# A change to a kernel

A Trainium2 kernel in raw Bass. Each change is traced through the code before it is run; then its result is given, and at the end why.

## The inputs

From the reference program:

~~~python
D_MODEL = 1024
BATCH = 1
SEQ = 256
DEPTH = 2
N_MIXERS = 2
N_POOL_GROUPS = 4
POOL_GROUP = D_MODEL // N_POOL_GROUPS
POOL_WINDOWS = (2, 4, 8, 16)
N_HEADS = 16
QK_NOPE = 64
QK_ROPE = 32
V_HEAD = 64
Q_LORA = D_MODEL // 4
KV_LORA = D_MODEL // 8
ROPE_THETA = 10000.0
D_FF = 11 * D_MODEL // 4
Q_BLOCK = 128
EPS = 1e-6
N_MOD = 9
N_POOL_LAYERS = (DEPTH + 1) // 2
N_MLA_LAYERS = DEPTH // 2
ATTN_SCALE = (QK_NOPE + QK_ROPE) ** -0.5
DEPTH_2 = 1
N_HEADS_A = 8
N_KV_HEADS_A = 2
HEAD_DIM_A = 64
IDX_HEADS = 8
IDX_DIM = 64
TOPK_MAX = 256
CONV_CH = 512
CONV_WIDTH = 31
N_MEM = 256
MEM_HEADS = 4
MEM_HEAD_DIM = 128
N_BRANCHES = 3
N_GROUPS = 4
EXPERTS_PER_GROUP = 8
N_EXPERTS = N_GROUPS * EXPERTS_PER_GROUP
TOP_K_INNER = 2
D_FF_EXPERT = 256
IN_COLS = sum(SPLIT_SIZES)
_drawn_inputs = setup_inputs
def setup_inputs(seed=0):
    out = dict(first_inputs(seed))
    for name, value in second_inputs(seed + 1).items():
        if name != "x":
            out[name + "_2"] = value
    return out
def setup_inputs(seed=0):
    import zlib
    import numpy as np
    out = dict(_drawn_inputs(seed))
    spreads = {}
    factors = {'pool_b': 2.883,
     'mla_q_norm': 4.269,
     'g_mix_2': 3.305,
     'b_gate_2': 8.0,
     'g_qa_2': 8.0,
     'g_ka_2': 8.0,
     'g_idx_k_2': 5.437,
     'conv_b_2': 8.0,
     'ln_g_2': 15.05,
     'ln_b_2': 37.712,
     'g_mem_2': 8.0,
     'g_qm_2': 8.0,
     'g_km_2': 8.0,
     'b_rg_2': 64.0,
     'b_re_2': 58.167,
     'g_ffn_2': 7.681}
    for name, (base, spread) in spreads.items():
        noise = np.random.default_rng([zlib.crc32(name.encode()), seed]).standard_normal(out[name].shape)
        drawn = base * np.exp(spread * noise) if base else spread * noise
        out[name] = __import__('jax').numpy.asarray(drawn.astype(out[name].dtype))
    for name, factor in factors.items():
        out[name] = (out[name] * factor).astype(out[name].dtype)
    return out
~~~

## The kernel

This version passes the check below. Parts that the changes do not touch are left out, as marked.

~~~python
from contextlib import ExitStack
import numpy as np
import concourse.bass as bass
from concourse import mybir
F32 = mybir.dt.float32
F32R = mybir.dt.float32r
ACT = mybir.ActivationFunctionType
ALU = mybir.AluOpType
AX_X = mybir.AxisListType.X
P = 128
T = 2
S = 256
D = 1024
KD = D // P
# ... lines 15 to 26 left out
CONVW = 31
# ... lines 28 to 30 left out
class Queues:
    NAMES = ("tensor", "vector", "scalar", "gpsimd", "sync")
# ... lines 33 to 40 left out
        self.last, self.seen = {}, {}
# ... lines 42 to 44 left out
    def wait(self, waits):
# ... lines 46 to 51 left out
        for w in waits:
            if w.value > self.seen.get(w.sem.name, 0):
# ... lines 54 to 58 left out
    def put(self, name, fn, waits, own=True):
# ... lines 60 to 62 left out
        if own and name in self.last and name != "tensor":
            waits.append(self.last[name])
        value = self.values[name].get(index) if self.values else None
        tok = Tok(name, index, self.sems[name], value)
        self.last[name] = tok
# ... lines 68 to 86 left out
def build(nc, I, out_ap):
    ctx = ExitStack()
    with ctx:
        def sb(name, shape, dt=F32):
            return ctx.enter_context(nc.sbuf_tensor(name, shape, dt))
# ... lines 92 to 96 left out
        Q = Queues({n: sem(f"done_{n}") for n in Queues.NAMES})
        def pe(fn, *w):
            return Q.put("tensor", fn, w)
        def dve(fn, *w, own=True):
            return Q.put("vector", fn, w, own)
        def act(fn, *w, own=True):
            return Q.put("scalar", fn, w, own)
        def pool(fn, *w, own=True):
            return Q.put("gpsimd", fn, w, own)
        PS = ctx.enter_context(nc.psum_tensor("banks", [P, 8, 512], F32))
        PB = [PS[:, i, :] for i in range(8)]
        YB = [[0, 1], [2, 3]]
        AB = [4, 5]
        raw = [sb(f"raw{i}", [P, CHUNK]) for i in range(NRAW)]
        uh = [sb(f"uh{i}", [P, UNIT], F32R) for i in range(NUNIT)]
        ul = [sb(f"ul{i}", [P, UNIT], F32R) for i in range(NUNIT)]
        ident = sb("ident", [P, P])
        x = sb("x", [P, T, D])
        hh = sb("hh", [P, KD, S], F32R)
        hl = sb("hl", [P, KD, S], F32R)
        Gs = sb("Gs", [P, 3, D])
        G = [Gs[:, i, :] for i in range(3)]
        bh = sb("bh", [P, 4, S], F32R)
        bl = sb("bl", [P, 4, S], F32R)
        gT_h = [bh[:, 2 * i:2 * i + 2, :] for i in range(2)]
        gT_l = [bl[:, 2 * i:2 * i + 2, :] for i in range(2)]
        sg = sb("sg", [P, T, 256])
        ug = [sb(f"ug{i}", [P, T, 256]) for i in range(2)]
        full = sb("full", [P, 2, 512])
        ab = sb("ab", [P, 6, 2, KD])
        ngc = sb("ngc", [P, 96])
        cc = sb("cc", [P, 48])
        sc = sb("sc", [P, KD])
        st = sb("st", [P, 280])
        comb = Gs[:, 0, 0:64].rearrange("p (t n) -> p t n", t=T)
# ... lines 132 to 138 stand in the diff
            def arena(*shape):
                n = int(np.prod(shape))
                a = AR[:, at[0]:at[0] + n]
                at[0] += n
                assert at[0] <= ARENA, at[0]
                if len(shape) == 2:
                    a = a.rearrange("p (a b) -> p a b", b=shape[1])
                elif len(shape) == 3:
                    a = a.rearrange("p (a b c) -> p a b c", b=shape[1], c=shape[2])
                return a
            chunks = []
            def plan_rows(key, w, k0, kk, c0, n, conv=True):
                v = w.rearrange("(k p) n -> p k n", p=P)[:, k0:k0 + kk, c0:c0 + n]
                chunks.append((key, [(v, kk, n, 0)], kk, n, conv))
            def plan_block(key, w, c0, n, K=KD):
# ... lines 154 to 163 left out
            def plan_ada(i, j):
                w = I["ada_w"][i]
                for k0 in (0, 4):
                    plan_rows(("ada", i, j), w, k0, 4, j * 512, 512, conv=False)
# ... lines 168 to 222 left out
            def pump():
                while nxt[0] < len(chunks) and (nxt[0] < NRAW or nxt[0] - NRAW in chunk_rel):
                    m = nxt[0]
                    key, pcs, kk, n, conv = chunks[m]
# ... lines 227 to 229 left out
                    for v, k_, n_, c0 in pcs:
                        w = v.shape[-1]
                        base += 16
                        tok = Q.dma("sync", lambda e, d=slot[:, :, c0:c0 + w], v=v: e.dma_start(d, v), waits,
# ... lines 234 to 246 left out
            def convert(u):
                m, h, kk, n = units[u]
# ... lines 249 to 268 left out
            later, rate, spent, after_unit = [], [1.5], [0.0], [lambda: None]
# ... lines 270 to 275 left out
            def flush(mark=None):
                while later and not (mark is not None and mark in done_marks):
                    later.pop(0)[1]()
                spent[0] = 0.0
            done_marks = set()
            def put_off(weight, fn):
                later.append((weight, fn))
            def put_mark(mark):
                later.append((0.0, lambda: done_marks.add(mark)))
            def take_unit(key):
# ... lines 286 to 291 left out
                m, h, kk, n = units[u]
# ... lines 293 to 302 left out
            def take_raw(key):
                m = cpos[0]
                k, pcs, kk, n, conv = chunks[m]
                assert k[:len(key)] == key and not conv, (k, key)
                cpos[0] += 1
                return m, raw[m % NRAW][:, 0:kk * n].rearrange("p (k n) -> p k n", n=n), dma_tok[m]
            def give_raw(m, tok):
                chunk_rel[m] = [tok]
                pump()
            def linear(key, K, lhi, llo, lt, banks, first=True, last=True, mid=None):
                k = 0
                tok = None
                while k < K:
                    u, hi, lo, kk, n, ut = take_unit(key)
# ... lines 317 to 319 left out
                    for t in range(T):
                        for j in range(kk):
                            for c in range((n + 511) // 512):
# ... lines 323 to 327 left out
                                s1 = last and k + j == K - 1
# ... lines 329 to 334 left out
                    k += kk
                    step(rate[0])
                    after_unit[0]()
                ahead(upos[0] - 1)
                return tok
            loads = [0]
            def load(dst, src, *w, q="gpsimd"):
# ... lines 342 to 348 stand in the diff
            l2 = []
            r0 = 0
            where = {}
            for nm, rows in (("c", 8), ("mla_q_norm", 2), ("mla_kv_norm", 1), ("g_mix_2", 8), ("conv_b_2", 4),
                             ("ln_g_2", 4), ("ln_b_2", 4), ("g_mem_2", 8), ("g_ffn_2", 8)):
                l2.append(load(stk2[r0:r0 + rows, :], I[nm].rearrange("a (k p) -> (a k) p", p=P), q="scalar"))
                where[nm] = r0
                r0 += rows
            t_n = load(stk1, I["norm_g"].rearrange("i m (k p) -> (i m k) p", p=P), q="scalar")
            t_x = [load(x[:, t, :], I["x"][0, t * P:(t + 1) * P, :], q="scalar") for t in range(T)]
            def col(nm, k):
                return cc[:, where[nm] + k:where[nm] + k + 1]
            tp = pe(lambda e: e.transpose(PB[7][:, 0:r0], stk2[0:r0, :], ident[0:r0, 0:r0]), t_id, l2)
            t_cc = dve(lambda e: e.tensor_copy(cc[:, 0:r0], PB[7][:, 0:r0]), tp)
            t_sc = act(lambda e: e.activation(sc[:, :], cc[:, 0:8], ACT.Silu), t_cc)
            tp = pe(lambda e: e.transpose(PB[6][:, 0:96], stk1, ident[0:96, 0:96]), t_n)
            t_ng = dve(lambda e: e.tensor_copy(ngc[:, :], PB[6][:, 0:96]), tp)
            free[7] = [t_cc]
            free[6] = [t_ng]
            def bcast_row(src, n):
                return src.to_broadcast([P, n])
            g_tok, g_done = {}, {}
            def load_G(s, *w):
                i, m = s // 3, s % 3
                src = I["norm_g"][i, 2 * m + 1:2 * m + 2, :]
                g_tok[s] = load(G[s % 3][:, :], src.to_broadcast([P, D]), *w)
            load_G(0)
            load_G(1)
            load_G(2, t_ng, t_cc)
            t_ab = load(adab[0:36, :], I["ada_b"].rearrange("i (j n) -> (i j) n", n=512), q="scalar")
# ... lines 379 to 399 stand in the diff
                        gc = ngc[:, i * 48 + (s % 3) * 16 + half * 4:i * 48 + (s % 3) * 16 + half * 4 + 4]
# ... lines 401 to 447 stand in the diff
                tv = dve(lambda e: e.tensor_scalar(v, ss, 1.0 / n, EPS, ALU.mult, ALU.add), w)
                ts = act(lambda e: e.activation(r, v, ACT.Sqrt), tv)
                dve(lambda e: e.reciprocal(r, r), ts)
                dve(lambda e: e.tensor_tensor(a, r, r, ALU.mult))
                dve(lambda e: e.tensor_tensor(a, a, v, ALU.mult))
                dve(lambda e: e.tensor_scalar(a, a, -0.5, 1.5, ALU.mult, ALU.add))
# ... lines 454 to 460 stand in the diff
                toks = []
                for k0 in range(0, K, 2):
                    b = RB[rb[0] % 4]
                    rb[0] += 1
                    nk = min(2, K - k0)
                    for k in range(nk):
                        for t in range(T):
                            tp = pe(lambda e, k=k, t=t, b=b: e.transpose(
                                PB[b][:, k * S + t * P:k * S + (t + 1) * P], src(t, k0 + k), ident[:, :]),
                                waits, free[b], t_id)
                    ps = PB[b][:, 0:nk * S].rearrange("p (k n) -> p k n", n=S)
                    H, L = (dst_h[:, k0:k0 + nk, :], dst_l[:, k0:k0 + nk, :]) if dst_h is not None else (None, None)
                    fl = full[:, (k0 // 2) % 2, 0:nk * S].rearrange("p (k n) -> p k n", n=S)
                    if scale is None:
                        th = act(lambda e: e.activation(H, ps, ACT.Copy), tp, wdst)
                        tl = dve(lambda e: e.tensor_tensor(L, ps, H.bitcast(F32), ALU.subtract), th)
                        fr = [th, tl]
                    elif func is None:
                        if keep is not None:
                            fl = keep[:, k0:k0 + nk, :]
# ... lines 481 to 487 stand in the diff
                            free[b] = fr
                            continue
                        th = act(lambda e: e.activation(H, fl, ACT.Copy), tf)
                        tl = dve(lambda e: e.tensor_tensor(L, fl, H.bitcast(F32), ALU.subtract), th)
                    else:
                        for k in range(nk):
                            sc_, bi_ = scale(k0 + k), bias(k0 + k)
                            tf = act(lambda e: e.activation(fl[:, k, :], ps[:, k, :], func, bias=bi_, scale=sc_),
                                     tp, wdst)
                        th = act(lambda e: e.activation(H, fl, ACT.Copy))
# ... lines 498 to 502 left out
            def prenorm(waits=(), src=None, dst=None):
                src = x if src is None else src
                dst = xn if dst is None else dst
                for t in range(T):
                    ta = row_squares(st[:, 4 + t:5 + t], src[:, t, :], waits[t:t + 1] if len(waits) == T else waits)
                rstd(st[:, 6:8], st[:, 4:6], D, ta)
                for t in range(T):
                    tk = dve(lambda e: e.tensor_scalar(dst[:, t, :], src[:, t, :], st[:, 6 + t:7 + t], None,
# ... lines 511 to 515 left out
            def pre(s, keep=None, split=True):
                wd = [Q.last["tensor"]]
                flush()
                tk = prenorm(x_tok)
                toks = to_T(rows_xn, KD, hh if split else None, hl, scale=lambda k: ab[:, s, 0, k:k + 1],
                            bias=lambda k: ab[:, s, 1, k:k + 1],
                            keep=keep, waits=[tk], wdst=wd + ab_tok[s])
                last_pe_xn[:] = [Q.last["tensor"]]
                return toks
            def post(s, src, weight, waits, psum=True):
# ... lines 526 to 529 left out
                if psum:
                    t0 = row_squares(st[:, 4:5], src(0), waits)
# ... lines 532 to 534 left out
                else:
                    for t in range(T):
                        t1 = row_squares(st[:, 4 + t:5 + t], src(t), waits)
# ... lines 538 to 554 left out
            def ffn_like(nb, kin, kout, toks, between, combine=None):
                def spread(b):
                    i = b % 2
                    for f in range(2):
                        for t in range(T):
                            tp = pe(lambda e, f=f, t=t: e.transpose(
# ... lines 561 to 579 left out
                for b in range(nb):
                    i = b % 2
                    tok = linear(kin(b), KD, lh, ll, toks, [[AB[0]], [AB[1]]], mid=(lambda b=b: spread(b - 1)) if b else None)
                    for t in range(T):
                        ta = act(lambda e, t=t: e.activation(sg[:, t, :], PB[AB[t]][:, 0:256], ACT.Silu), tok, ff["sg"])
                        if combine is None:
                            td = dve(lambda e, t=t: e.tensor_tensor(ug[i][:, t, :], sg[:, t, :], PB[AB[t]][:, 256:512],
                                                                   ALU.mult), ta, ff["ugfree"][i])
                        else:
                            td = dve(lambda e, t=t: e.scalar_tensor_tensor(
# ... lines 590 to 621 left out
            t_rc = load(rc, I["rc_c"].rearrange("g n -> (g n)").unsqueeze(0).to_broadcast([P, 4 * S])
                        .rearrange("p (g n) -> p g n", n=S))
            t_pb = load(pbb, I["pool_b"].rearrange("a g n -> a (g n)").to_broadcast([P, D]))
            t_ps = load(psb, I["pool_scale"].to_broadcast([P, D]))
# ... lines 626 to 629 left out
            t_mem = load(mrow, I["mem_2"][0].rearrange("(t p) n -> p t n", p=P), x_tok)
            pre(1, keep=hp[:, :, 8:264], split=False)
            tk = prenorm([t_mem], mrow, mrow)
            mtoks = to_T(lambda t, k: mrow[:, t, k * P:(k + 1) * P], KD, hh, hl,
                         scale=lambda k: col("g_mem_2", k), waits=[tk], wdst=[Q.last["tensor"]])
            mtr = [Q.last["tensor"]]
            zt = []
            for g in range(4):
                src = hp[:, 2 * g:2 * g + 2, :]
                n = 272
                for m in range(g + 1):
                    sh = 1 << m
                    n -= sh
                    dst = (sA, sB)[m % 2]
                    dve(lambda e, dst=dst, src=src, n=n, sh=sh: e.tensor_tensor(
                        dst[:, :, 0:n], src[:, :, 0:n], src[:, :, sh:sh + n], ALU.add))
                    src = dst
                o = 8 - (1 << g)
                z = zT[:, 2 * g:2 * g + 2, :]
                dve(lambda e, z=z, src=src, o=o, g=g: e.tensor_tensor(
                    z, src[:, :, o:o + S], rc[:, g:g + 1, :].to_broadcast([P, 2, S]), ALU.mult), t_rc, mtr)
                zt.append(dve(lambda e, z=z, g=g: e.tensor_tensor(z, z, hp[:, 2 * g:2 * g + 2, 8:264], ALU.subtract)))
            tok = linear(("kv",), KD, lh, ll, mtoks, [[4], [5]])
            tok2 = linear(("kv",), KD, lh, ll, mtoks, [[0], [2]])
            for t in range(T):
                tk = act(lambda e: e.activation(KM[:, t, :], PB[4 + t], ACT.Copy), tok)
                free[4 + t] = [tk]
# ... lines 657 to 663 stand in the diff
                    b = YB[t][g // 2]
                    for k in range(2):
                        tp = pe(lambda e, g=g, t=t, k=k, b=b: e.matmul(
                            PB[b][:, (g % 2) * 256:(g % 2) * 256 + 256], zT[:, 2 * g + k, t * P:(t + 1) * P],
                            w[:, 2 * g + k, :], start=(k == 0), stop=(k == 1)), zt[g], dt, free[b])
            give_raw(m, tp)
            for t in range(T):
                for h in range(2):
                    b = YB[t][h]
                    o = yp[:, t, h * 512:(h + 1) * 512]
                    td = dve(lambda e, o=o, b=b, h=h: e.tensor_tensor(o, PB[b][:, :], pbb[:, h * 512:(h + 1) * 512],
                                                                     ALU.add), tp, t_pb)
# ... lines 676 to 682 stand in the diff
                x1, x2 = v[:, :, 0:half], v[:, :, half:2 * half]
                c = cos.unsqueeze(1).to_broadcast([P, nh, half])
                s = sin.unsqueeze(1).to_broadcast([P, nh, half])
                a, b = tmp[0], tmp[1]
                a = a[:, 0:nh * half].rearrange("p (h d) -> p h d", d=half)
                b = b[:, 0:nh * half].rearrange("p (h d) -> p h d", d=half)
# ... lines 689 to 693 left out
                return dve(lambda e: e.tensor_tensor(x2, x2, b, ALU.add))
            def attention(nh, hd, vd, qrow, krow, kshare, vrow, orow, scale, tq, bufs, mask=None, extra=None):
# ... lines 696 to 699 left out
                sums = st[:, 64:64 + 2 * nh]
                result = []
                cp = {}
                def zero(h):
                    i = h % 2
                    for t in range(T):
                        pe(lambda e, t=t: e.transpose(PB[6][0:hd, t * P:(t + 1) * P], qrow(h, t), ident[:, :]),
                           tq, free[6])
                    for t in range(T):
                        tp = pe(lambda e, t=t: e.transpose(PB[6][0:hd, S + t * P:S + (t + 1) * P], krow(h // kshare, t),
                                                           ident[:, :]))
                    tc = act(lambda e: e.activation(qk[i][0:hd, :], PB[6][0:hd, :], ACT.Copy), tp, fq[i])
                    free[6] = [tc]
                    cp[h] = tc
                def one(h):
                    i = h % 2
                    b = AB[i]
                    tc = cp[h]
                    for t in range(T):
                        ts = pe(lambda e, t=t: e.matmul(PB[b][:, t * S:(t + 1) * S], qk[i][0:hd, t * P:(t + 1) * P],
                                                        qk[i][0:hd, S:2 * S], start=True, stop=True), tc, free[b])
                    fq[i] = [ts]
                    if mask is not None:
                        sv = sm[i].rearrange("p (t n) -> p t n", n=S)
                        tm = dve(lambda e: e.tensor_tensor(sv, PB[b][:, :].rearrange("p (t n) -> p t n", n=S), mask,
                                                           ALU.add), ts)
                        free[b] = [tm]
                    else:
                        sv = PB[b][:, :].rearrange("p (t n) -> p t n", n=S)
                    m2 = mx[:, 2 * i:2 * i + 2]
                    dve(lambda e: e.tensor_reduce(m2, sv, AX_X, ALU.max), ts)
                    tm = dve(lambda e: e.tensor_scalar(m2, m2, -scale, None, ALU.mult))
                    for t in range(T):
                        te = act(lambda e, t=t: e.activation(pr[i][:, t * S:(t + 1) * S], sv[:, t, :], ACT.Exp,
                                                             bias=m2[:, t:t + 1], scale=scale,
                                                             accum_out=sums[:, 2 * h + t:2 * h + t + 1]), tm, fp[i])
                    if mask is None:
                        free[b] = [te]
                    ex[h] = te
                def two(h):
                    i = h % 2
                    for c in range(2):
                        for t in range(T):
                            tp = pe(lambda e, c=c, t=t: e.transpose(
# ... lines 744 to 806 left out
            for t in range(T):
                td = dve(lambda e, t=t: e.tensor_copy(lat[:, t, :], PB[AB[t]][:, 0:416]), tok)
                free[AB[t]] = [td]
                for c, (a, n) in enumerate(((0, 256), (256, 128))):
                    ts = act(lambda e, t=t, c=c, a=a, n=n: e.activation(
                        full[:, 1, 0:n], lat[:, t, a:a + n], ACT.Square,
                        accum_out=st[:, 10 + 2 * c + t:11 + 2 * c + t]), td)
# ... lines 814 to 819 left out
            for k in range(3):
                b = 6 if k < 2 else 7
                for t in range(T):
                    tp = pe(lambda e, k=k, t=t, b=b: e.transpose(
                        PB[b][:, (k % 2) * S + t * P:(k % 2) * S + (t + 1) * P], lat[:, t, k * P:(k + 1) * P],
                        ident[:, :]), td, free[b])
                dst = cqT[:, k, :] if k < 2 else ckT
# ... lines 827 to 831 left out
            for k in range(2):
                m, w, dt = take_raw(("uq",))
                for t in range(T):
                    for c in range(3):
                        tp = pe(lambda e, k=k, t=t, c=c, w=w: e.matmul(
# ... lines 837 to 851 left out
            for nm, tgt in (("mla_w_uk", 0), ("mla_w_uv", 1)):
                m, w, dt = take_raw((nm,))
                for t in range(T):
                    for c in range(2):
                        b = YB[t][c]
                        tp = pe(lambda e, t=t, c=c, w=w, b=b: e.matmul(
                            PB[b][:, :], ckT[:, t * P:(t + 1) * P], w[:, 0, c * 512:(c + 1) * 512],
                            start=True, stop=True), dt, tc, free[b])
                        if tgt == 0:
                            tk = act(lambda e, t=t, c=c, b=b: e.activation(
                                krv[:, t, 8 * c:8 * c + 8, 0:64], PB[b][:, :].rearrange("p (h d) -> p h d", d=64),
                                ACT.Copy), tp)
                        else:
                            tk = act(lambda e, t=t, c=c, b=b: e.activation(vr[:, t, c * 512:(c + 1) * 512], PB[b][:, :],
                                                                          ACT.Copy), tp)
                        free[b] = [tk]
                give_raw(m, tp)
            for t in range(T):
                rope(lat[:, t, 384:416].rearrange("p (h d) -> p h d", h=1), T, 1, 16, ropeC[:, 0, t, :], ropeC[:, 1, t, :],
                     tmpA, t_rp)
                dve(lambda e, t=t: e.tensor_copy(krv[:, t, :, 64:96],
                                                 lat[:, t, 384:416].unsqueeze(1).to_broadcast([P, 16, 32])))
                tk2 = rope(qrv[:, t, :, 64:96], T, 16, 16, ropeC[:, 0, t, :], ropeC[:, 1, t, :], tmpA, ta)
            att = attention(16, 96, 64, lambda h, t: qrv[:, t, h, :], lambda h, t: krv[:, t, h, :], 1,
                           lambda c, h: vr[:, c, h * 64:(h + 1) * 64],
                           lambda t: orow_a[:, t, :].rearrange("p (h d) -> p h d", d=64),
                           96 ** -0.5, [tk, tk2], (qk, pr, pT, None, st[:, 96:100]))
            flush()
            wd = [Q.last["tensor"]]
            toks = to_T(lambda t, k: orow_a[:, t, k * P:(k + 1) * P], KD, hh, hl,
                        waits=att, wdst=wd)
            tok = linear(("mo",), KD, lh, ll, toks, YB)
# ... lines 884 to 886 left out
            QK = arena(T, 19, 64)
            V = arena(T, 128)
            QM = arena(T, 4, 128)
            wi = arena(T, 8)
            gqk = arena(3, 64)
            gqm = arena(2, 128)
            rp32 = arena(2, T, 32)
            cw = arena(4, CONVW)
            uT = arena(4, 286)
            mask = arena(T, S)
# ... lines 897 to 903 stand in the diff
            yc = G[0].rearrange("p (k n) -> p k n", n=S)
            ht = G[2]
            qk = [flat2(ug[0][:, :, :]), flat2(ug[1][:, :, :])]
            pT = [ht[:, 0:512], ht[:, 512:1024]]
            KMv = KM.rearrange("p t (h d) -> p t h d", d=P)
            base = list(x_tok)
            tgn = [load(gqk[:, i:i + 1, :], I[nm].unsqueeze(0).to_broadcast([P, 1, 64]), base)
                   for i, nm in enumerate(("g_qa_2", "g_ka_2", "g_idx_k_2"))]
            tgn += [load(gqm[:, i, :], I[nm].to_broadcast([P, 128]), base) for i, nm in enumerate(("g_qm_2", "g_km_2"))]
            t_rp = load(rp32, I["rope32_c"].rearrange("p (a t d) -> p a t d", a=2, t=2), base)
            t_cm = load(mask, I["cap_c"].rearrange("p (t n) -> p t n", n=S), base)
            cwr = om[0:CONVW, 0, :]
            t_bg = load(adab[0:6, :], I["b_gate_2"].rearrange("a (j n) -> (a j) n", n=512), base)
            tk = prenorm(x_tok)
            toks = to_T(rows_xn, KD, hh, hl, scale=lambda k: col("g_mix_2", k), waits=[tk], wdst=[Q.last["tensor"]])
            t_cw = load(cwr, I["conv_w_2"][0].rearrange("j a n -> j (a n)"), Q.last["tensor"])
            tz = dve(lambda e: e.memset(uT[:, :, 0:30], 0.0), base)
            def norm_steps(v, nh, hd, gains, waits):
                ss, rr = st[:, 20:20 + 2 * nh], st[:, 42:42 + 2 * nh]
                def squares(t):
                    tmp = ht[:, 0:nh * hd].rearrange("p (h d) -> p h d", d=hd)
                    dve(lambda e: e.tensor_tensor(tmp, v(t), v(t), ALU.mult), waits)
                    dve(lambda e: e.tensor_reduce(ss[:, t * nh:(t + 1) * nh], tmp, AX_X, ALU.add))
                def scaled(t):
                    dve(lambda e: e.tensor_tensor(v(t), v(t), rr[:, t * nh:(t + 1) * nh].unsqueeze(2)
                                                  .to_broadcast([P, nh, hd]), ALU.mult))
                def gained(t, a, n, g):
                    dve(lambda e: e.tensor_tensor(v(t)[:, a:a + n, :], v(t)[:, a:a + n, :],
                                                  g.to_broadcast([P, n, hd]), ALU.mult), tgn)
                for t in range(T):
                    put_off(nh * hd * 2.1e-3, lambda t=t: squares(t))
                put_off(1.5, lambda: rstd(rr, ss, hd))
                for t in range(T):
                    put_off(nh * hd * 1.1e-3, lambda t=t: scaled(t))
# ... lines 938 to 948 left out
            def ix_copy(h):
                i = h % 2
                src = (lambda t: QK[:, t, 10, :]) if h < 0 else (lambda t: QK[:, t, 11 + h, :])
                dst = pr[0][0:64, 0:S] if h < 0 else qk[i][0:64, 0:S]
                for t in range(T):
                    tp = pe(lambda e: e.transpose(PB[6][0:64, t * P:(t + 1) * P], src(t), ident[:, :]),
# ... lines 955 to 957 left out
            def ix_score(h):
# ... lines 959 to 964 left out
                ta = act(lambda e: e.activation(pT[h % 2], PB[b], ACT.Relu, scale=0.125), ts, ix.get(("d", h - 2)),
                         Q.last["vector"] if h < 2 else [])
                free[b] = [ta]
                for t in range(T):
# ... lines 969 to 971 left out
                    else:
                        td = dve(lambda e: e.scalar_tensor_tensor(
                            score[:, t, :], rl[:, t, :], wi[:, t, h:h + 1], score[:, t, :], ALU.mult, ALU.add), ta)
                ix["d", h] = td
            def index_steps():
                put_off(0.0, lambda: ix_copy(-1))
                for h in range(9):
# ... lines 979 to 983 left out
                    put_off(0.8, go)
                put_off(0.6, lambda: dve(lambda e: e.tensor_tensor(score, score, mask, ALU.min), t_cm))
                for r in range(8):
                    for t in range(T):
                        def mark(t=t):
                            m8 = st[:, 260 + 8 * t:268 + 8 * t]
                            dve(lambda e: e.max(m8, score[:, t, :]))
                            dve(lambda e: e.match_replace(score[:, t, :], m8, score[:, t, :], MARK))
                        put_off(0.8, mark)
                def to_mask():
                    dve(lambda e: e.tensor_scalar(score, score, MARK, None, ALU.is_equal))
                    dve(lambda e: e.scalar_tensor_tensor(mask, mask, 0.0, score, ALU.is_gt, ALU.mult))
                    ix["mask"] = dve(lambda e: e.tensor_scalar(mask, mask, -1.0, -NEG, ALU.add, ALU.mult))
# ... lines 997 to 1007 stand in the diff
            fill = []
            def filler(n):
                for _ in range(n):
                    if fill:
                        conv_done[0] = conv_taps(*fill.pop(0))
            conv_done = [None]
# ... lines 1014 to 1018 left out
            def conv_transposes():
                for k in range(4):
                    tp = pe(lambda e: e.transpose(PB[7][:, k * 32:k * 32 + CONVW], cwr[:, k * P:(k + 1) * P],
                                                  ident[0:CONVW, 0:CONVW]), t_cw, free[7])
                tc = dve(lambda e: e.tensor_copy(cw, PB[7][:, 0:128].rearrange("p (k j) -> p k j", j=32)[:, :, 0:CONVW]),
                         tp)
                free[7] = [tc]
                tcw = tc
                for k0 in (0, 2):
                    b = 6 if k0 else 5
                    for k in range(2):
                        for t in range(T):
                            tp = pe(lambda e: e.transpose(
                                PB[b][:, k * S + t * P:k * S + (t + 1) * P], ca[:, t, (k0 + k) * P:(k0 + k + 1) * P],
                                ident[:, :]), t_u, free[b])
                    tc = act(lambda e: e.activation(
# ... lines 1035 to 1049 stand in the diff
                    src = PB[b]
                    if n_ == 0:
                        tk = act(lambda e: e.activation(ca[:, t, :], src, ACT.Copy), tok)
                    elif n_ == 1:
                        tk = act(lambda e: e.activation(full[:, t, :], src, ACT.Sigmoid), tok)
                        t_u = dve(lambda e: e.tensor_tensor(ca[:, t, :], ca[:, t, :], full[:, t, :], ALU.mult), tk)
                    elif n_ == 2:
                        act(lambda e: e.activation(QK[:, t, 10, :], src[:, 0:64], ACT.Copy), tok, base)
                        tk = act(lambda e: e.activation(wi[:, t, :], src[:, 64:72], ACT.Copy, scale=8 ** -0.5), tok)
                    elif n_ == 3:
                        tk = act(lambda e: e.activation(QK[:, t, 11:19, :], f64(src), ACT.Copy), tok)
                    elif n_ == 4:
                        tk = act(lambda e: e.activation(QK[:, t, 0:8, :], f64(src), ACT.Copy), tok)
                    elif n_ == 5:
                        act(lambda e: e.activation(QK[:, t, 8:10, :], f64(src[:, 0:128]), ACT.Copy), tok)
                        tk = act(lambda e: e.activation(V[:, t, :], src[:, 128:256], ACT.Copy), tok)
                    else:
                        tk = act(lambda e: e.activation(QM[:, t, :, :], src.rearrange("p (h d) -> p h d", d=128),
                                                        ACT.Copy), tok)
# ... lines 1069 to 1105 left out
            btoks = to_T(lambda t, k: om[:, t, k * P:(k + 1) * P], 4, bh, bl, waits=ix["att"],
                         wdst=[Q.last["tensor"]])
            norm_steps(lambda t: QM[:, t, :, :], 4, 128, [(0, 4, gqm[:, 0:1, :])], tqm)
            norm_steps(lambda t: KMv[:, t, :, :], 4, 128, [(0, 4, gqm[:, 1:2, :])], base)
            def go_m():
                ix["mem"] = attention(
# ... lines 1112 to 1114 left out
                    128 ** -0.5, [Q.last["vector"]], (qk, pr, pT, None, st[:, 96:100]), extra=lambda: filler(3))
                put_mark("mem")
            put_off(0.0, go_m)
# ... lines 1118 to 1120 left out
            flush("mem")
            def branch(btoks, g, gt):
                tb = linear(("br",), 4, lbh, lbl, btoks, YB)
                tks = []
                for c in range(2):
                    for t in range(T):
                        b = YB[t][c]
                        o = gt(c, t)
                        tk = dve(lambda e: e.tensor_tensor(o, o, PB[b], ALU.mult), tg[g, c], tb)
                        free[b] = [tk]
                        if g != 0:
                            tk = dve(lambda e: e.tensor_tensor(ga[:, c, t, :], ga[:, c, t, :], o, ALU.add))
                        filler(1)
                return tk
            fill_rate[0] = 3
            after_unit[0] = lambda: filler(fill_rate[0])
            branch(btoks, 0, lambda c, t: ga[:, c, t, :])
            btoks = to_T(lambda t, k: om[:, t, k * P:(k + 1) * P], 4, bh, bl, waits=ix["mem"],
                         wdst=[Q.last["tensor"]])
# ... lines 1140 to 1146 stand in the diff
                                                  ident[:, :]), tcv, free[6 + t])
            for t in range(T):
                s6, s2 = st[:, 20 + 8 * t:26 + 8 * t], st[:, 40 + 2 * t:42 + 2 * t]
                dve(lambda e: e.bn_stats(s6, PB[6 + t]), tp)
                dve(lambda e: e.bn_aggr(s2, s6))
                dve(lambda e: e.tensor_copy(st[:, 50 + t:51 + t], s2[:, 1:2]))
            rstd(st[:, 52:54], st[:, 50:52], 1)
            for t in range(T):
                tk = dve(lambda e: e.tensor_scalar(om[:, t, :], PB[6 + t], st[:, 40 + 2 * t:41 + 2 * t],
                                                   st[:, 52 + t:53 + t], ALU.subtract, ALU.mult),
                         Q.last["tensor"])
                free[6 + t] = [tk]
            btoks = to_T(lambda t, k: om[:, t, k * P:(k + 1) * P], 4, bh, bl, scale=lambda k: col("ln_g_2", k),
                         bias=lambda k: col("ln_b_2", k), func=ACT.Silu, waits=[tk], wdst=[Q.last["tensor"], tk])
            tk = branch(btoks, 1, lambda c, t: gc[:, c, t, :])
            toks = to_T(lambda t, k: ga[:, k // 4, t, (k % 4) * P:(k % 4 + 1) * P], KD, hh, hl,
                        waits=[tk], wdst=[Q.last["tensor"]])
            tok = linear(("wo",), KD, lh, ll, toks, YB)
            for t in range(T):
                for h in range(2):
                    xs = x[:, t, h * 512:(h + 1) * 512]
                    tk = dve(lambda e, xs=xs, t=t, h=h: e.tensor_tensor(xs, xs, ypsum(t, h), ALU.add), tok)
# ... lines 1169 to 1171 left out
            hf = arena(KD, S)
            wr = arena(KD, 36)
            rbias = arena(36)
            tw = [load(wr[:, :, 0:4], I["w_rg_2"][0].rearrange("(k p) n -> p k n", p=P), x_tok),
                  load(wr[:, :, 4:36], I["w_re_2"][0].rearrange("(k p) n -> p k n", p=P), x_tok),
                  load(rbias[:, 0:4], I["b_rg_2"].to_broadcast([P, 4]), x_tok),
                  load(rbias[:, 4:36], I["b_re_2"].to_broadcast([P, 32]), x_tok)]
            tie = arena(8)
            tw.append(load(tie, I["tie_c"].to_broadcast([P, 8]), x_tok))
# ... lines 1181 to 1183 left out
            toks = to_T(rows_xn, KD, hh, hl, scale=lambda k: col("g_ffn_2", k),
                        keep=hf, waits=[tk], wdst=[Q.last["tensor"], tk])
            for t in range(T):
                for k in range(KD):
                    tp = pe(lambda e, t=t, k=k: e.matmul(PB[7][:, t * 64:t * 64 + 36], hf[:, k, t * P:(t + 1) * P],
                                                         wr[:, k, :], start=(k == 0), stop=(k == KD - 1)),
                            toks[k], tw, free[7])
            for t in range(T):
# ... lines 1192 to 1198 left out
                ta = act(lambda e, gl=gl, ngm=ngm, gs=gs, z=z: e.activation(z[:, 8:12], gl, ACT.Exp, bias=ngm, scale=1.0,
                                                                       accum_out=gs), tn)
# ... lines 1201 to 1218 left out
                tn = dve(lambda e, dv=dv, v8=v8: e.tensor_tensor(dv, v8[:, 1:2], v8[:, 0:1], ALU.subtract))
# ... lines 1220 to 1225 left out
                dve(lambda e, o1=o1, o2=o2, w2=w2: e.scalar_tensor_tensor(o1, o2, w2, o1, ALU.mult, ALU.add))
                cv = comb[:, t, :].rearrange("p (g e) -> p g e", e=8)
                tcb = dve(lambda e, cv=cv, o1=o1, oh=oh: e.tensor_tensor(
                    cv, o1.unsqueeze(1).to_broadcast([P, 4, 8]), oh.unsqueeze(2).to_broadcast([P, 4, 8]), ALU.mult))
# ... lines 1230 to 1232 left out
            for t in range(T):
                for h in range(2):
                    xs = x[:, t, h * 512:(h + 1) * 512]
                    tk = dve(lambda e, xs=xs, t=t, h=h: e.tensor_tensor(xs, xs, ypsum(t, h), ALU.add), tok)
                outs.append(load(out_ap[0, t * P:(t + 1) * P, :], x[:, t, :], tk, q="sync"))
            if Q.active in (None, "sync"):
                Q.wait(outs)
            assert cpos[0] == len(chunks), (cpos, len(chunks))
        flow()
        Q.counted()
        block = ctx.enter_context(nc.Block())
        def emit(name):
            def body(eng):
                Q.begin(name, eng)
# ... lines 1247 to 1253 left out
_INS = ["x", "c", "ada_w", "ada_b", "norm_g", "ffn_w_in", "ffn_w_out", "pool_w", "pool_b", "pool_scale",
        "mla_w_in", "mla_q_norm", "mla_kv_norm", "mla_w_uq", "mla_w_uk", "mla_w_uv", "mla_w_o", "mem_2",
        "g_mix_2", "w_in_2", "b_gate_2", "g_qa_2", "g_ka_2", "g_idx_k_2", "conv_w_2", "conv_b_2", "ln_g_2",
        "ln_b_2", "g_mem_2", "w_mem_kv_2", "g_qm_2", "g_km_2", "w_br_a_2", "w_br_b_2", "w_br_m_2", "w_o_2",
        "g_ffn_2", "w_rg_2", "b_rg_2", "w_re_2", "b_re_2", "w_up_2", "w_down_2"]
# ... lines 1259 to 1264 stand in the diff
        n = np.clip(t + w // 2, 0, S) - np.clip(t - w // 2, 0, S)
        rc.append(1.0 / n)
    out["rc_c"] = np.asarray(rc, dtype=f)
    for half, name in ((16, "rope16_c"), (32, "rope32_c")):
        inv = (10000.0 ** (-(np.arange(half, dtype=f) / f(half)))).astype(f)
        ang = (t.astype(f)[:, None] * inv[None, :]).astype(f).astype(np.float64)
        cs = np.stack([np.cos(ang), np.sin(ang)])
        out[name] = np.ascontiguousarray(cs.reshape(2, T, P, half).transpose(2, 0, 1, 3).reshape(P, -1)).astype(f)
    ca = (t[None, :] <= t[:, None]).astype(f)
    ca = np.where(ca > 0, f(3e38), f(NEG))
    out["cap_c"] = np.ascontiguousarray(ca.reshape(T, P, S).transpose(1, 0, 2).reshape(P, -1))
    out["tie_c"] = np.arange(8, 0, -1).astype(f)[None, :]
# ... lines 1277 to 1293 left out
~~~

## The check

Each version is built for the chip and then run in the instruction-level simulator with its race detector on. The run must end, and the outputs must be finite and agree with the reference within bounds. A version can fail by a data race, a semaphore race, a deadlock, NaN or inf, wrong values, a read of memory that it has not written, or a refusal by the build. The simulator fills memory that was never written with NaN and refuses most reads of bytes that still belong to an earlier tile.

## Change 1, to the kernel above

~~~diff
--- before.py
+++ after.py
@@ -132,7 +132,7 @@
         AR = sb("arena", [P, ARENA])
         adab = sb("adab", [P, 512])
         kvm = sb("kvm", [P, 2, T, 512])
-        ones = sb("ones", [P, P])
+        sum4 = sb("sum4", [P, P])
         def flow():
             free = {i: [] for i in range(8)}
             at = [0]
@@ -342,7 +342,7 @@
                 loads[0] += 1
                 s = sem(f"load{loads[0]}")
                 return Q.dma(q, lambda e: e.dma_start(dst, src), w, s, 16)
-            t_ones = dve(lambda e: e.memset(ones[:, :], 1.0))
+            t_s4 = load(sum4[:, :], I["sum4_c"], q="scalar")
             t_id = load(ident[:, :], I["ident_c"], q="scalar")
             stk1 = G[2][0:96, 0:128]
             stk2 = G[2][0:48, 128:256]
@@ -379,21 +379,17 @@
             ab_tok = {s: [] for s in range(6)}
             xn = arena(T, D)
             XN_END = at[0]
-            acc, bz = arena(2, 512), arena(2, 512)
-            dtmp = arena(512)
-            bz_tok, acc_free, n_ada = {}, {}, [0]
-            def clear_bz():
-                return dve(lambda e: e.memset(bz, 0.0), [acc_free[n] for n in acc_free])
-            def ada_end(i, j, tok, dtmp=dtmp):
+            def ada_end(i, j, tok):
                 s, kind, half = i * 3 + j // 6, (j // 2) % 3, j % 2
                 if kind == 2:
                     g = G[s % 3][:, half * 512:half * 512 + 512]
                     tk = dve(lambda e: e.scalar_tensor_tensor(g, PB[7], 1.0, g, ALU.add, ALU.mult), tok, g_tok[s])
                     g_done.setdefault(s, []).append(tk)
                 else:
-                    d = dtmp.rearrange("p (a b) -> p a b", b=P)
+                    d = full[:, 1, :].rearrange("p (a b) -> p a b", b=P)
                     dve(lambda e: e.tensor_tensor(d, PB[7].rearrange("p (a b) -> p a b", b=P),
-                                                  ident[:, :].unsqueeze(1).to_broadcast([P, 4, P]), ALU.mult), tok)
+                                                  ident[:, :].unsqueeze(1).to_broadcast([P, 4, P]), ALU.mult),
+                        tok, Q.last["scalar"])
                     dst = ab[:, s, 1 - kind, half * 4:half * 4 + 4]
                     tk = dve(lambda e: e.tensor_reduce(dst, d, AX_X, ALU.add))
                     if kind == 1:
@@ -401,47 +397,32 @@
                         tk = dve(lambda e: e.scalar_tensor_tensor(dst, dst, 1.0, gc, ALU.add, ALU.mult), t_ng)
                     ab_tok[s].append(tk)
                 free[7] = [tk]
-            def ada_pe(i, j):
-                for q in range(2):
-                    m, w, dt = take_raw(("ada", i, j))
-                    for k in range(4):
-                        kk = q * 4 + k
-                        tok = pe(lambda e: e.matmul(PB[7], sc[:, kk:kk + 1].to_broadcast([P, P]), w[:, k, :],
-                                                    start=(kk == 0), stop=False), dt, t_sc,
-                                 free[7] if kk == 0 else [])
-                    give_raw(m, tok)
+            def ada(i, j):
+                got = [take_raw(("ada", i, j)) for _ in range(2)]
                 r = i * 18 + j
-                tok = pe(lambda e: e.matmul(PB[7], ident[0:36, r:r + 1].to_broadcast([36, P]),
-                                            adab[0:36, :], start=False, stop=True), t_ab, t_id)
-                ada_end(i, j, tok, full[:, 0, :])
-            def ada_dve(i, j):
-                n = n_ada[0]
-                n_ada[0] += 1
-                p = n % 2
-                tb = load(bz[0:1, p, :], I["ada_b"][i:i + 1, j * 512:(j + 1) * 512], t_bz, acc_free.get(n - 2))
-                got = [take_raw(("ada", i, j)) for _ in range(2)]
-                def one(k):
-                    m, w, dt = got[k // 4]
-                    a = acc[:, p, :]
-                    o = bz[:, p, :] if k == 0 else a
-                    tk = dve(lambda e: e.scalar_tensor_tensor(a, w[:, k % 4, :], sc[:, k:k + 1], o, ALU.mult,
-                                                              ALU.add),
-                             dt, t_sc, [tb, acc_mm.get(n - 2)] if k == 0 else [])
-                    if k == 0:
-                        acc_free[n] = tk
-                    if k % 4 == 3:
-                        give_raw(m, tk)
-                    if k == 7:
-                        acc_mm[n] = pe(lambda e: e.matmul(PB[7], ones[:, :], a, start=True, stop=True), tk, free[7])
-                        later.insert(min(3, len(later)), (1.2, lambda: ada_end(i, j, acc_mm[n])))
-                for k in range(8):
-                    put_off(0.6, lambda k=k: one(k))
-            acc_mm = {}
-            t_bz = clear_bz()
-            def ada(i, j):
-                ada_dve(i, j)
+                def parts():
+                    pe(lambda e: e.matmul(PB[7][0:32, :], ident[0:36, r:r + 1].to_broadcast([36, 32]),
+                                          adab[0:36, :], start=True, stop=False), t_ab, t_id, free[7])
+                    for k in range(KD):
+                        m, w, dt = got[k // 4]
+                        g = (k + 1) % 4
+                        tok = pe(lambda e: e.matmul(
+                            PB[7][32 * g:32 * g + 32, :], sc[:, k:k + 1].to_broadcast([P, 32]), w[:, k % 4, :],
+                            start=(k < 3), stop=(k >= 4)), dt, t_sc)
+                        if k % 4 == 3:
+                            give_raw(m, tok)
+                    ada_s[i, j] = act(lambda e: e.activation(full[:, 0, :], PB[7], ACT.Copy), tok,
+                                      Q.last["vector"])
+                def total():
+                    tok = pe(lambda e: e.matmul(PB[7], sum4[:, :], full[:, 0, :], start=True, stop=True),
+                             ada_s[i, j], t_s4)
+                    full_pe[:] = [tok]
+                    ada_end(i, j, tok)
+                parts()
+                put_off(1.3, total)
+            ada_s, full_pe = {}, []
             def warm():
-                act(lambda e: e.activation(st[:, 258:259], ones[:, 0:1], ACT.Sqrt), t_ones)
+                act(lambda e: e.activation(st[:, 258:259], sum4[:, 0:1], ACT.Sqrt), t_s4)
             def rstd(dst, ss, n, *w, weight=1.0):
                 c = ss.shape[-1]
                 v, r, a = st[:, 128:128 + c], st[:, 160:160 + c], st[:, 192:192 + c]
@@ -454,7 +435,7 @@
                 return dve(lambda e: e.scalar_tensor_tensor(dst, r, weight, a, ALU.mult, ALU.mult))
             def row_squares(dst, src, *w):
                 o = full[:, :, :].rearrange("p a b -> p (a b)")
-                return act(lambda e: e.activation(o, src, ACT.Square, accum_out=dst), w)
+                return act(lambda e: e.activation(o, src, ACT.Square, accum_out=dst), w, full_pe)
             RB = [6, 7, 4, 5]
             rb = [0]
             def to_T(src, K, dst_h, dst_l, scale=None, bias=None, func=None, keep=None, waits=(), wdst=()):
@@ -481,7 +462,7 @@
                         for k in range(nk):
                             sc_, bi_ = scale(k0 + k), (bias(k0 + k) if bias is not None else 0.0)
                             tf = dve(lambda e: e.tensor_scalar(fl[:, k, :], ps[:, k, :], sc_, bi_, ALU.mult, ALU.add),
-                                     tp, wdst)
+                                     tp, wdst, full_pe)
                         fr = [tf]
                         if H is None:
                             toks += [[tf]] * nk
@@ -657,7 +638,8 @@
                 tk = act(lambda e: e.activation(VM[:, t, :], PB[2 * t], ACT.Copy), tok2)
                 free[2 * t] = [tk]
             for a in ada_pool:
-                ada_pe(*a)
+                ada(*a)
+                flush()
             m, w, dt = take_raw(("pw",))
             for g in range(4):
                 for t in range(T):
@@ -676,7 +658,6 @@
                     free[b] = [td]
                     tk = dve(lambda e, o=o, h=h: e.tensor_tensor(o, o, psb[:, h * 512:(h + 1) * 512], ALU.mult), t_ps)
             post(1, lambda t: yp[:, t, :], 1.0, [tk], psum=False)
-            t_bz = clear_bz()
             ffn(0, 1)
             ffn(1, 0)
             def rope(v, n_t, nh, half, cos, sin, tmp, *w, dve=dve):
@@ -897,7 +878,6 @@
             score = arena(T, S)
             pr = [flat2(sg[:, :, :]), arena(512)]
             ga = arena(2, T, 512)
-            ptmp = arena(S)
             om = xf[:, 0:1024].rearrange("p (t n) -> p t n", t=T)
             ca = xf[:, 1024:2048].rearrange("p (t n) -> p t n", t=T)
             gm = [G[1].rearrange("p (t n) -> p t n", t=T), ca]
@@ -997,11 +977,6 @@
                 put_off(1.4, to_mask)
             def conv_taps(k, j):
                 y, u, w = yc[:, k, :], uT[:, k, j:j + S], cw[:, k, j:j + 1]
-                if k >= 2:
-                    if j == 0:
-                        return pool(lambda e: e.tensor_scalar(y, u, w, col("conv_b_2", k), ALU.mult, ALU.add), t_uT)
-                    pool(lambda e: e.tensor_scalar(ptmp, u, w, None, ALU.mult))
-                    return pool(lambda e: e.tensor_tensor(y, y, ptmp, ALU.add))
                 if j == 0:
                     return dve(lambda e: e.tensor_scalar(y, u, w, col("conv_b_2", k), ALU.mult, ALU.add), t_uT)
                 return dve(lambda e: e.scalar_tensor_tensor(y, u, w, y, ALU.mult, ALU.add))
@@ -1035,15 +1010,12 @@
                         uT[:, k0:k0 + 2, 30:286], PB[b].rearrange("p (k n) -> p k n", n=S), ACT.Copy), tp, tz)
                     free[b] = [tc]
                 return [tc, tcw]
-            t_uT, pool_last, fill_rate = [], [None], [0]
+            t_uT, fill_rate = [], [0]
             for n_, (c0, n) in enumerate(PROJ):
                 b0, b1 = pairs[n_ % 2]
                 def go_conv():
                     t_uT.append(conv_transposes())
-                    fill[:] = [(k, j) for j in range(CONVW) for k in (0, 1)]
-                    for j in range(CONVW):
-                        for k in (2, 3):
-                            pool_last[0] = conv_taps(k, j)
+                    fill[:] = [(k, j) for j in range(CONVW) for k in range(4)]
                 mid = go_conv if n_ == 3 else None
                 tok = linear(("pj",), KD, lh, ll, toks, [[b0], [b1]], mid=mid)
                 for t, b in ((0, b0), (1, b1)):
@@ -1140,7 +1112,7 @@
             branch(btoks, 2, lambda c, t: gm[c][:, t, :])
             filler(999)
             fill_rate[0] = 0
-            tcv = [conv_done[0], Q.last["vector"], pool_last[0]]
+            tcv = [conv_done[0], Q.last["vector"]]
             for k0 in range(4):
                 for t in range(T):
                     tp = pe(lambda e: e.transpose(PB[6 + t][:, k0 * P:(k0 + 1) * P], yc[:, k0, t * P:(t + 1) * P],
@@ -1259,6 +1231,7 @@
 def _constants():
     f = np.float32
     out = {"ident_c": np.eye(P, dtype=f)}
+    out["sum4_c"] = np.tile((np.arange(P) % 32 == 0).astype(f)[:, None], (1, P))
     t = np.arange(S)
     rc = []
     for w in (2, 4, 8, 16):
~~~

### Trace

1. The diff, in order.
- `ones` [P,P] becomes `sum4` [P,P], the same size.
- The memset of `ones` becomes a load `t_s4` on the scalar queue.
- Arenas `acc`, `bz`, `dtmp` go; the scratch `d` of `ada_end` moves to `full[:, 1, :]`, with a wait on `Q.last["scalar"]`.
- `ada_pe` and `ada_dve` go; the new `ada` uses PB[7], four 32-partition slices, `full[:, 0, :]`, `ada_s`, `full_pe`.
- `warm` reads `sum4`.
- `row_squares` and the DVE branch of `to_T` also wait on `full_pe`.
- The pool phase calls `ada` and then `flush()`.
- The second `clear_bz` and `ptmp` go.
- Convolution taps for k=2,3 move from GpSimd to DVE; `fill` grows to 124 entries.
- `pool_last` goes, and a constant `sum4_c` is added.

2. New constant. `np.arange(P) % 32 == 0` is true at rows 0, 32, 64 and 96, tiled over 128 columns: [128,128] float32, matching `sum4[:, :]`. The declaration of constants is left out; `ident_c` comes from the same dictionary. `warm` waits on `t_s4` and the total matmul waits on `t_s4`, so both first reads follow the load.

3. Accumulation in `parts()`. The bias matmul writes PB[7][0:32] with K=36, M=32, N=512, start=True, stop=False.
- k=0: g=1, partitions 32:64, start=True.
- k=1: g=2, start=True. k=2: g=3, start=True.
- k=3: g=0, start=False, so it adds to the bias.
- k=4: g=1, start=False, stop=True.
- k=5: g=2. k=6: g=3. k=7: g=0, stop=True.
Could the start at g=1 clear the bits of g=0, whose group is still open? The Trainium skill's PSUM page says that `first_mm` on trn2 clears the bank only on the quadrants the output touches. Each quadrant gets exactly one start, so all four sums survive. N=512 fp32 is one bank, and output starts 0/32/64/96 are legal column tiles.

4. The total. Partition 32g holds one partial sum, the same in all 32 rows of its group. `sum4.T @ full[:, 0, :]` gives row0+row32+row64+row96 on every partition: the bias once and k=0..7 once each. All 128 partitions of PB[7] were written before the copy. Both matmul operands are F32 in SBUF.

5. PB[7] order. The bias matmul waits `free[7]`, and the other matmuls follow it on TensorE, where matmuls complete in program order. The ACT copy waits the last `tok`. The total waits `ada_s[i, j]`, so the bank is read before it is overwritten. `ada_end` then sets `free[7] = [tk]`. Does a second `ada` or another PB[7] user run before the deferred total? In the pool loop `flush()` follows each call. `pre` flushes before `to_T`. Inside `linear`, `step(rate[0])` runs after each unit with budget 1.5 against weight 1.3. The other call sites, and the bank used by `spread`, are left out, so nothing can be charged there.

6. Raw slots. `got` takes two chunks, k=0..3 read the first and k=4..7 the second; `give_raw` at k=3 and k=7 hands over the token of the last reader. Matmul completion order makes that token cover the earlier ones.

7. `full[:, 0, :]`. Its writer is the ACT copy, with waits on `tok` and `Q.last["vector"]` plus ACT's own last token. Earlier DVE uses are covered, and an earlier total precedes `tok` on TensorE. After the total, `row_squares` and `tf` wait `full_pe`. The Sigmoid writes to `full` and the activation branch of `to_T` lack `full_pe`, but both belong to the last stage, and they wait on later TensorE tokens (`tok`, `tp`), which cover the total.

8. `full[:, 1, :]`. The DVE multiply waits the total and `Q.last["scalar"]`, so earlier ACT writers are closed. The reverse is less tight: `row_squares` writes all of `full` on ACT and waits `w, full_pe`, with no explicit wait for the DVE reduce. Which callers can meet it?
- Pool phase: `post(1, ..., [tk], psum=False)` waits on a DVE token later than every `ada_end`. Closed.
- A later `pre`: `x_tok` comes from DVE adds after the preceding post, so totals finished inside the preceding `linear` are covered.
- A further `ada`: its ACT copy waits `Q.last["vector"]`, which orders ACT behind the previous reduce. If the last `ada` before a `pre` is kind 2, `ada_end` does not touch `full` at all.
- First `pre`: `x_tok` would be DMA tokens. If the last projection drained there is kind 0 or 1, the Square and the multiply both start on the total's token and race. The list of those first calls is left out.
- `post` from PSUM waits a linear token; whether that covers the reduce rests on left-out conversion waits.
This remains a possible race that no printed caller establishes.

9. `adab` is now read by every projection. It is overwritten by `t_bg`, which waits `base = list(x_tok)`. The last projection scales G for site 5 through a DVE instruction waiting on its total, and the final x update on DVE must follow that gain. The adab reads precede the total on TensorE. Ordered.

10. Removed `bz` and `acc`: their memset, loads and readers all go together. `dtmp` is no longer named in the printed lines. The arena shrinks, and `ptmp` has no remaining printed reader.

11. Convolution. `fill` lists j=0..30, each with k=0..3: 124 taps. For every k, j=0 comes first and writes `yc` with the bias; it waits `t_uT`. Later taps read `y`, ordered by the DVE wait on its own last token. `tcw` inside `t_uT` covers `cw`. `filler(999)` drains the list before `tcv`, which holds `conv_done[0]` and `Q.last["vector"]`, so all four blocks of `yc` are complete before the transposes. Dropping `pool_last` loses no wait, because GpSimd no longer writes `yc`. `scalar_tensor_tensor` on SBUF operands with a [P,1] scalar is legal on DVE, as k=0,1 already show.

12. Weighing. Arithmetic, quadrants, constant, slots and convolution close. The riskiest new access is the scratch `d` in `full[:, 1, :]` against `row_squares`; `Q.last["scalar"]`, the `Q.last["vector"]` wait of the ACT copy and the DVE tokens in `x_tok` close the visible cases. The first `pre` stays open on unseen lines and is the leading alternative, a data race. The forecast is a pass with moderate confidence.

Verdict before the run: it passes the check (chance of passing: 66 in 100).

### Result

The version failed with a data race.

~~~text
RaceCondition: Single-core race (core 0)
WRITE(full) without proper synchronization with prior op WRITE(full) which is Activation instruction #21, but this WRITE is only synchronized with Activation instructions through #20.
Prior Instruction I-12810 : ACT Activation wait:S[done_scalar]>=5 out=[dt.float32@full_set:[[1024, 128], [1, 1024]], dt.float32@st_set+4:[[280, 128], [1, 1]]] in=[dt.float32@x_set:[[2048, 128], [1, 1024]], 0, 1, 0] func=ActivationFunctionType.Square  update:S[done_scalar]++1
Current Instruction I-8952 : DVE TensorTensor wait:S[done_vector]>=9 out=[dt.float32@full_set+512:[[1024, 128], [1, 512]]] in=[dt.float32@banks_set+3584:[[4096, 128], [1, 512]], dt.float32@ident_set:[[128, 128], [0, 4], [1, 128]]] op=AluOpType.mult  update:S[done_vector]++1
~~~

## Trying a fix

Step 8 left this open under "First `pre`". Activation #21 is the Square of `row_squares` for t=0. The DVE TensorTensor at `full_set+512`, reading bank 7, is the multiply of `ada_end`; it covers Activation only through #20. `full_pe` names the total, not the DVE reduce.

~~~diff
--- before.py
+++ after.py
@@ -393,4 +393,5 @@
                     dst = ab[:, s, 1 - kind, half * 4:half * 4 + 4]
                     tk = dve(lambda e: e.tensor_reduce(dst, d, AX_X, ALU.add))
+                    full_pe.append(tk)
                     if kind == 1:
                         gc = ngc[:, i * 48 + (s % 3) * 16 + half * 4:i * 48 + (s % 3) * 16 + half * 4 + 4]
~~~

The Square now also waits for the reduce, which follows the multiply on DVE, so both uses of `full[:, 1, :]` end first. The next total resets the list, but its bias matmul waits `free[7]`, which covers that reduce. The wait points backwards in program order, so no cycle arises, and no space is added. The main risk is a second fault: a `post` or other user of PB[7] or `full` that runs while a total is still deferred, on left-out lines. Chance of passing: 72 in 100.

The patched version passed the check.

The pass confirms that the Square lacked an order behind the scratch's DVE users; the patched version was not run on a chip. `full_pe.append(tk)` cures the fault by a real wait, and adds nothing for kind 2. It gives up the overlap of that Square with the multiply and reduce. A private scratch in `ada_end` would also mend it. That no left-out user meets a pending total was a guess.

## Why change 1 failed

A semaphore wait orders an engine only behind the work whose token it names and whatever that work was itself ordered after. The Trainium skill's architecture page says that engines run in parallel and synchronize only through semaphores. Before the change, the deferred `ada_end` used its own arena `dtmp`, so no Square touched its scratch. A chip is exposed too: squares landing between the multiply and the reduce would spoil `ab`; how often was not run.

The trace in hindsight. Step 8 found the exact pair and then left it unresolved: "The list of those first calls is left out." Step 12 turned that into a pass.

The printed code gave strong grounds for a race. `pre` runs `flush()` and then `prenorm(x_tok)`, and reads `ab_tok[s]` only afterwards. The totals of kinds 0 and 1 for that site must therefore be issued before its `to_T`. The printed `t_x` loads are DMAs, so waiting for them does not order the Square behind the scratch's users. A later ACT copy, issued after that total by a further `ada` call and waiting `Q.last["vector"]`, could have ordered it, but no printed line shows one there.

The "later `pre`" bullet considered only totals finished inside the preceding `linear`. It skipped a total issued by `pre`'s own `flush()`, which an older `x_tok` cannot cover. The patched version orders that case as well.

Step 10 treated the loss of `dtmp` as the loss of a name. In the old pool phase, where `ada_pe` did pass `full[:, 0, :]`, the later DVE token given to `post` ordered the Square.

Step 8 also missed the Square into `full[:, 1, 0:n]` in the `lat` loop; its wait on `td` orders it behind earlier DVE work.

To carry over. When scratch moves from a private buffer into one shared by two engines, check both directions: a wait on another engine's last token covers only what was issued before it, so the next writer there must be ordered after the scratch's last use, by that use's own token or by any token ordered after it. Follow deferred work through the `flush()` that issues it.
